# A change to a kernel

A Trainium2 kernel in Tile. Each change is traced through the code before it is run; then its result is given, and at the end why.

## The inputs

From the reference program:

~~~python
D_MODEL = 1024
BATCH = 1
SEQ = 512
DEPTH = 1
RET_HEADS = D_MODEL // 256
RET_QK_DIM = D_MODEL
RET_V_DIM = 2 * D_MODEL
RET_HEAD_QK = RET_QK_DIM // RET_HEADS
RET_HEAD_V = RET_V_DIM // RET_HEADS
RET_CHUNK = 128
ROPE_BASE = 10000.0
GN_EPS = 1e-5
CONV_DIM = D_MODEL
CONV_WIDTH = 31
LN_EPS = 1e-5
RMS_EPS = 1e-6
IN_SPLITS = (RET_QK_DIM, RET_QK_DIM, RET_V_DIM, RET_V_DIM, CONV_DIM, CONV_DIM, CONV_DIM, D_MODEL, D_MODEL)
IN_WIDTH = sum(IN_SPLITS)
MEM_LEN = 256
EPS = 1e-6
HEAD_DIM = 64
ATTN_WIDTH = D_MODEL // 2
ATTN_Q_HEADS = ATTN_WIDTH // HEAD_DIM
ATTN_KV_HEADS = 2
ATTN_REP = ATTN_Q_HEADS // ATTN_KV_HEADS
KV_WIDTH = ATTN_KV_HEADS * HEAD_DIM
WINDOW = 128
ATTN_BLOCK = 128
SGU_WIDTH = D_MODEL - ATTN_WIDTH
SGU_GROUP_DIM = 64
SGU_GROUPS = SGU_WIDTH // SGU_GROUP_DIM
SGU_CHUNK = 128
IN_WIDTH_2 = ATTN_WIDTH + 2 * KV_WIDTH + 2 * SGU_WIDTH
X_HEADS = 4
X_HEAD_DIM = D_MODEL // X_HEADS
N_GROUPS = 4
EXPERTS_PER_GROUP = 8
TOP_K = 2
MOE_BLOCK = 256
def setup_inputs(seed=0):
    out = dict(first_inputs(seed))
    for name, value in second_inputs(seed + 1).items():
        if name != "x":
            out[name + "_2"] = value
    return out
def setup_inputs(seed=0):
    import zlib
    import numpy as np
    out = dict(_drawn_inputs(seed))
    spreads = {}
    factors = {'conv_b': 4.25,
     'conv_ln_g': 4.19,
     'conv_ln_b': 8.0,
     'post_norm_g': 3.744,
     'q_norm_2': 2.953,
     'attn_sinks_2': 4.419,
     'sgu_norm_2': 4.14,
     'out_norm_sgu_2': 2.86,
     'norm_cross_2': 6.414,
     'norm_mem_2': 5.247,
     'cq_norm_2': 5.503,
     'ck_norm_2': 5.935,
     'norm_ffn_2': 8.0}
    for name, (base, spread) in spreads.items():
        noise = np.random.default_rng([zlib.crc32(name.encode()), seed]).standard_normal(out[name].shape)
        drawn = base * np.exp(spread * noise) if base else spread * noise
        out[name] = __import__('jax').numpy.asarray(drawn.astype(out[name].dtype))
    for name, factor in factors.items():
        out[name] = (out[name] * factor).astype(out[name].dtype)
    return out
~~~

## The kernel

This version passes the check below. Parts that the changes do not touch are left out, as marked.

~~~python
import math
from collections import deque
from contextlib import ExitStack
import numpy as np
import concourse.bass as bass
import concourse.tile as tile
from concourse import mybir
# ... lines 8 to 13 stand in the diff
AX = mybir.AxisListType
PSUM = bass.MemoryType.PSUM
DRAM = bass.MemoryType.DRAM
T, D = 512, 1024
KT = D // 128
NT = T // 128
TWO_PI = 2.0 * math.pi
PI_C1 = 6.28125
# ... lines 22 to 30 stand in the diff
    p = np.arange(128)
    c[:, C_ID:C_ID + 128] = np.eye(128)
    c[:, C_TRI:C_TRI + 128] = p[:, None] < p[None, :]
    c[:, C_SGU:C_SGU + 128] = p[:, None] <= p[None, :]
    kj = np.arange(256)
    dist = p[:, None] + 128 - kj[None, :]
    c[:, C_BAND:C_BAND + 256] = np.where((dist >= 0) & (dist < 128), 0.0, -3.0e38)
    c[:, C_IOTA:C_IOTA + 64] = np.arange(64)[None]
    c[:, C_FREQ] = (10000.0 ** (-np.arange(128) / 128)).astype(np.float32)
    c[:, C_M0] = p < 64
# ... lines 41 to 46 stand in the diff
    dec = np.zeros((4, 128, 512), np.float32)
    for h in range(4):
        lg = np.log1p(-np.exp2(-5.0 - h))
# ... lines 50 to 56 stand in the diff
    V_OFF[_n] = _o
    _o += _r
V_N = _o
R_SPEC = ["q_norm_2", "k_norm_2", "attn_sinks_2", "sgu_norm_2", "cq_norm_2"]
def layouts(inp):
    d = {}
    d["vec"] = np.ascontiguousarray(np.concatenate(
        [np.asarray(inp[n]).reshape(r, 128) for n, r in V_SPEC]).T)
    d["cwt"] = np.ascontiguousarray(np.asarray(inp["conv_w"])[0].reshape(31, KT, 128).transpose(2, 1, 0))
    d["sgwt"] = np.ascontiguousarray(np.asarray(inp["sgu_w_2"]).transpose(2, 0, 1))
    d["sgbt"] = np.ascontiguousarray(np.asarray(inp["sgu_b_2"]).T)
# ... lines 68 to 75 stand in the diff
        self.slots, self.i = [], 0
    def add(self, *tiles):
        self.slots.append(tiles)
    def next(self):
        self.i += 1
        t = [p.tile(shape, dtype, name=name) for p, name, shape, dtype in self.slots[(self.i - 1) % len(self.slots)]]
        return t if len(t) > 1 else t[0]
def build(tc, I, out):
    nc = tc.nc
    V, A, G, PE = nc.vector, nc.scalar, nc.gpsimd, nc.tensor
    es = ExitStack()
    def pool(name, **kw):
        return tc.tile_pool(name=name, bufs=kw.pop("bufs", 1), reuse_waits="tile", **kw)
    cp = es.enter_context(pool("const"))
    pps = ExitStack()
    pp = pps.enter_context(pool("psum", bufs=8, space=PSUM))
    dp = es.enter_context(tc.tile_pool(name="scratch", bufs=1, space=DRAM))
    sp = es.enter_context(pool("small", bufs=4))
    wp = es.enter_context(pool("wring"))
    def ps():
        return pp.tile([128, 512], F32, name="ps")
    psx = [ps]
    raws, wsp = Ring(), Ring()
    RAW, HALF = [128, 4, 512], [128, 1024]
    for j in range(3):
        raws.add((wp, f"raw{j}", RAW, F32))
    def wsp_add(*pn):
        wsp.add(*[(p, n, HALF, F32R) for p, n in pn])
    for j in range(4):
        wsp_add((wp, f"wh{j}"), (wp, f"wl{j}"))
    def mm(o, l, r, start, stop):
        PE.matmul(o, l, r, start=start, stop=stop)
    def mm3(o, ah, al, bh, bl, start, stop):
# ... lines 109 to 117 stand in the diff
            if bgq:
                bgq.popleft()()
    def wload(parts, k0, nk=4):
        r = raws.next()
        c = 0
        for ap in parts:
            n = ap.shape[1]
            nc.sync.dma_start(r[:, :nk, c:c + n],
# ... lines 126 to 134 stand in the diff
            r, n = wload(parts, k0)
            for s in range(2):
                yield k0 + 2 * s, *wsplit(r[:, 2 * s:2 * s + 2, :n], n), n
    def proj_b(parts, xh, xl, kt, nbg=0, nbanks=4):
        b = [ps() for _ in range(nbanks)]
        for k0, wh, wl, n in chunks(parts, kt):
            for m in range(nbanks):
                c = slice(m * 128, m * 128 + 128)
                for j in range(2):
                    k = k0 + j
                    mm3(b[m], wh[:, j, c], wl[:, j, c], xh[:, k, :], xl[:, k, :], k == 0, k == kt - 1)
            bg(nbg)
        return b
    def proj_a(parts, xh, xl, kt, nbg=0, tiles=NT):
        b = [ps() for _ in range(tiles)]
        for k0, wh, wl, n in chunks(parts, kt):
            for m in range(tiles):
                c = slice(m * 128, m * 128 + 128)
                for j in range(2):
                    k = k0 + j
                    mm3(b[m][:, :n], xh[:, k, c], xl[:, k, c], wh[:, j, :n], wl[:, j, :n], k == 0, k == kt - 1)
            bg(nbg)
        return b
    cst = cp.tile([128, C_N], F32, name="cst")
    G.dma_start(cst, I["cst"])
    ident = cst[:, C_ID:C_ID + 128]
    mhalf = cp.tile([128, 32], F32, name="mhalf")
    V.memset(mhalf, -0.5)
    onesf = cp.tile([128, 128], F32, name="onesf")
    V.memset(onesf, 1.0)
    def rstd(o, ss, n, eps):
        V.tensor_scalar(o, ss, 1.0 / n, eps, OP.mult, OP.add)
        w = o.shape[1]
        G.tensor_tensor(o, o, mhalf[:, :w], op=OP.pow)
    def transpose(o, i):
        PE.transpose(o, i, ident[:i.shape[0], :i.shape[0]])
# ... lines 171 to 185 left out
    def vcol(n, j):
        o = V_OFF[n] + j
        return vec[:, o:o + 1]
# ... lines 189 to 227 left out
        early.append(lambda k=k: ada(k))
        if k in (3, 4, 5, 6):
            early.append(lambda k=k: x_load(k - 3))
    def mem_proj(w):
        b = [ps() for _ in range(2)]
        for k0 in range(0, KT, 4):
# ... lines 234 to 237 left out
            for s in range(2):
                wh, wl = wsplit(r[:, 2 * s:2 * s + 2, :])
# ... lines 240 to 245 left out
    for nb in range(2):
        bk = mem_proj(I["w_ck_2"][:, nb * 512:nb * 512 + 512])
        kS = zp.tile([128, 2, 2, 256], F32, name="kS")
        ss = sp.tile([128, 4], F32, name="ssk")
        for m in range(2):
            for h in range(2):
                A.activation(junk[:, :256], bk[m][:, h * 256:h * 256 + 256], AF.Square,
                             accum_out=ss[:, 2 * m + h:2 * m + h + 1])
        rs = sp.tile([128, 4], F32, name="rsk")
# ... lines 255 to 268 left out
    for nb in range(2):
# ... lines 270 to 285 left out
    V.tensor_add(modc, modp[:, :16], vec[:, V_OFF["b_ada"]:V_OFF["b_ada"] + 16])
# ... lines 287 to 289 left out
    for k in range(KT):
# ... lines 291 to 293 left out
        h32 = zp.tile([128, T], F32, name="h32", bufs=2)
        A.activation(h32, b, AF.Identity, scale=msc[:, k:k + 1], bias=modc[:, k:k + 1])
# ... lines 296 to 322 left out
    def conv_half(hf):
# ... lines 324 to 328 left out
        for m in range(4):
# ... lines 330 to 333 left out
            st = {}
            def tap(j, k=k, ap=ap, st=st):
                if j == 0:
                    st["o"] = rp.tile([128, T], F32, name="cvo", bufs=2)
# ... lines 338 to 348 left out
    def transposes(h, y):
        yH = rp.tile([128, 4, T], F32R, name="yH")
        yL = rp.tile([128, 4, T], F32R, name="yL")
        for it in range(NT):
# ... lines 353 to 356 left out
            bb = b.rearrange("p (f t) -> p f t", f=4)
# ... lines 358 to 361 left out
        for nb in range(2):
# ... lines 363 to 372 left out
    for h in range(4):
# ... lines 374 to 402 left out
        for jt in range(NT):
# ... lines 404 to 422 left out
        for it in range(NT):
# ... lines 424 to 427 left out
            st = sp.tile([128, 6], F32, name="bnst")
# ... lines 429 to 431 left out
            rs = sp.tile([128, 1], F32, name="bnrs")
# ... lines 433 to 481 left out
        bgq.append(lambda k2=k2: ada_gate(k2))
    gcol = cp.tile([128, 8], F32, name="gcol")
# ... lines 484 to 487 left out
        V.tensor_add(gcol, b[:, :8], vec[:, V_OFF["b_ada"] + 16:V_OFF["b_ada"] + 24])
        V.tensor_mul(gcol, gcol, vec[:, V_OFF["post_norm_g"]:V_OFF["post_norm_g"] + 8])
# ... lines 490 to 514 left out
        A.activation(cv[k], cv[k], AF.Silu, scale=vcol("conv_ln_g", k), bias=vcol("conv_ln_b", k))
    cH = xp.tile([128, KT, T], F32R, name="cH")
    cL = xp.tile([128, KT, T], F32R, name="cL")
    for nb in range(2):
# ... lines 519 to 529 left out
    for nb in range(2):
# ... lines 531 to 542 left out
    lp = p4.enter_context(pool("late", side="right"))
    jk = lp.tile([128, 512], F32, name="jk")
    xi_ = [0]
    def xslot(shape, dtype=F32R):
        xi_[0] += 1
        return lp.tile(shape, dtype, name=f"X{(xi_[0] - 1) % 5}")
    two = {"gain": 0, "xs": 0}
    def alt(n, shape=(128, D)):
        two[n] += 1
        return lp.tile(list(shape), F32, name=f"{n}{two[n] % 2}")
    def gain(ap):
        g = alt("gain")
        G.dma_start(g, ap.to_broadcast([128, D]))
        return g
    def block(parts, kt=KT):
        return list(chunks(parts, kt))
    def tile_mm(ws, xh, xl, o):
        n = ws[0][3]
        kt = 2 * len(ws)
        for k0, wh, wl, _ in ws:
            for j in range(2):
                k = k0 + j
                mm3(o[:, :n], xh(k), xl(k), wh[:, j, :n], wl[:, j, :n], k == 0, k == kt - 1)
    def xtile(xs):
        xT = xslot([128, 2, KT, 128])
        for hf in range(2):
# ... lines 569 to 572 left out
            bb = b.rearrange("p (k t) -> p k t", k=4)
# ... lines 574 to 576 left out
    def norm_tile(x, g):
        xs = alt("xs")
        ss = sp.tile([128, 1], F32, name="ss1")
        A.activation(xs, x, AF.Square, accum_out=ss)
        rs = sp.tile([128, 1], F32, name="rs1")
        rstd(rs, ss, D, 1e-6)
        V.scalar_tensor_tensor(xs, x, rs, g, op0=OP.mult, op1=OP.mult)
        return xs
    gb = alt("gain")
    for nb in range(2):
# ... lines 587 to 590 left out
    xr = [lp.tile([128, D], F32, name=f"xr{m}") for m in range(NT)]
    ssy = sp.tile([128, NT, 2], F32, name="ssy", bufs=1)
    for nb in range(2):
        ws = block([I["w_out"][0, :, nb * 512:nb * 512 + 512]])
        s = slice(nb * 512, nb * 512 + 512)
        for m in range(NT):
# ... lines 597 to 600 left out
            if nb == 1:
                xi = alt("xs")
                G.dma_start(xi, I["x"][0, m * 128:(m + 1) * 128, :])
                s1 = sp.tile([128, 1], F32, name="ss1")
                V.tensor_add(s1, ssy[:, m, 0:1], ssy[:, m, 1:2])
                rs = sp.tile([128, 1], F32, name="rs1")
# ... lines 607 to 615 left out
    def pmm():
        return pq.tile([128, 512], F32, name="pmm", bufs=3)
    def psc():
        return pq.tile([128, 512], F32, name="psc", bufs=2)
    def ptr():
        return pq.tile([128, 512], F32, name="ptr", bufs=2)
    def ppv():
        return pq.tile([128, 512], F32, name="ppv", bufs=1)
# ... lines 624 to 633 left out
    def bc(ap, n):
        return ap.unsqueeze(2).to_broadcast([128, ap.shape[1], n])
    W2 = I["w_in_2"]
    xT = []
    for m in range(NT):
        xs = norm_tile(xr[m], g_mix)
# ... lines 640 to 642 left out
    ws = block([W2[:, 512:768]])
    def xk(m):
        return (lambda k: xT[m][:, 0, k, :]), (lambda k: xT[m][:, 1, k, :])
    def head_norm(b, nh, g, o, perm):
        A.activation(jk[:, :nh * 64], b, AF.Square)
        ss = sp.tile([128, 8], F32, name="ss8")[:, :nh]
        V.tensor_reduce(ss, jk[:, :nh * 64].rearrange("p (h d) -> p h d", h=nh), AX.X, OP.add)
        rs = sp.tile([128, 8], F32, name="rs8")[:, :nh]
# ... lines 651 to 666 left out
    ws = block([W2[:, :512]])
    at = []
    sinkp = sink.rearrange("p (s j) -> p j s", s=2)
    for m in range(NT):
# ... lines 671 to 680 left out
        bb = bt.rearrange("p (j t) -> p j t", j=4)
# ... lines 682 to 728 left out
    ws = block([W2[:, 768:1280]])
    us = []
    for m in range(NT):
        b = pmm()
        tile_mm(ws, *xk(m), b)
        u = ap_.tile([128, 512], F32, name=f"u{m}")
        A.activation(u, b, AF.Gelu_apprx_tanh)
        us.append(u)
    ws = block([W2[:, 1280:1792]])
    g_out = alt("gain")
    G.dma_start(g_out, I["onorm"].to_broadcast([128, D]))
    mT = []
    for m in range(NT):
        b = pmm()
        tile_mm(ws, *xk(m), b)
        vg = ap_.tile([128, 512], F32, name="qn")
        A.activation(vg, b, AF.Gelu_apprx_tanh)
        ss = sp.tile([128, 1], F32, name="ss1")
        A.activation(jk, vg, AF.Square, accum_out=ss)
        rs = sp.tile([128, 1], F32, name="rs1")
        rstd(rs, ss, 512, 1e-6)
        V.scalar_tensor_tensor(vg, vg, rs, sgn, op0=OP.mult, op1=OP.mult)
        bo = ppv()
        for g in range(8):
            mm(bo[:, g * 64:g * 64 + 64], sgw[:, g, :], vg[:, g * 64:g * 64 + 64], True, True)
        sg = ap_.tile([128, 8, 64], F32, name="qj")
        V.tensor_add(sg, bo.rearrange("p (g d) -> p g d", g=8), bc(sgb, 64))
        sg = sg.rearrange("p g d -> p (g d)")
        V.tensor_mul(sg, sg, us[m])
        ss = sp.tile([128, 2], F32, name="ss2")
        A.activation(jk, at[m], AF.Square, accum_out=ss[:, 0:1])
        A.activation(jk, sg, AF.Square, accum_out=ss[:, 1:2])
        rs = sp.tile([128, 2], F32, name="rs2")
        rstd(rs, ss, 512, 1e-6)
        xs = alt("xs")
# ... lines 764 to 771 stand in the diff
                b = pmm()
                tile_mm(ws, lambda k: xTs(m, 0, k), lambda k: xTs(m, 1, k), b)
                V.tensor_add(xr[m][:, s], b, xr[m][:, s])
    out_proj(I["w_out_2"], lambda m, l, k: mT[m][:, l, k, :])
    p5.close()
    p5 = ExitStack()
    ap_ = p5.enter_context(pool("crs"))
    p6 = ExitStack()
    op_ = p6.enter_context(pool("ot", side="right"))
    kT = ap_.tile([128, 4, 2, 256], F32, name="kT")
    nc.sync.dma_start(kT.rearrange("p h d m -> p (h d m)"), kscr)
    vS = ap_.tile([128, 2, D], F32, name="vS")
    nc.sync.dma_start(vS.rearrange("p a b -> p (a b)"), vscr)
    cqg = ap_.tile([128, 256], F32, name="cqg")
    G.dma_start(cqg, I["rows"][:, 648:].to_broadcast([128, 256]))
    g_crs = gain(I["norm_cross_2"].unsqueeze(0))
    xT = []
    for m in range(NT):
        xs = norm_tile(xr[m], g_crs)
        xT.append(xtile(xs))
    oT = []
    for nb in range(2):
        ws = block([I["w_cq_2"][:, nb * 512:nb * 512 + 512]])
        for m in range(NT):
            b = pmm()
            tile_mm(ws, *xk(m), b)
            ss = sp.tile([128, 2], F32, name="ss2")
            for h in range(2):
                A.activation(jk[:, :256], b[:, h * 256:h * 256 + 256], AF.Square, accum_out=ss[:, h:h + 1])
            rs = sp.tile([128, 2], F32, name="rs2")
            rstd(rs, ss, 256, 1e-6)
            qn = ap_.tile([128, 512], F32, name="qn", bufs=2)
# ... lines 804 to 815 left out
            nm = sp.tile([128, 2], F32, name="nm2")
            V.tensor_reduce(nm, bs.rearrange("p (h t) -> p h t", h=2), AX.X, OP.max)
            V.tensor_scalar(nm, nm, -0.0625, None, OP.mult)
            P = ap_.tile([128, 2, 256], F32, name="P", bufs=2)
            sm = sp.tile([128, 2], F32, name="sm2")
            for h in range(2):
                A.activation(P[:, h], bs[:, h * 256:h * 256 + 256], AF.Exp, bias=nm[:, h:h + 1], scale=0.0625,
                             accum_out=sm[:, h:h + 1])
            V.reciprocal(sm, sm)
            for h in range(2):
                V.tensor_scalar(P[:, h], P[:, h], sm[:, h:h + 1], None, OP.mult)
# ... lines 827 to 830 left out
            PT = ap_.tile([128, 512], F32, name="PT", bufs=2)
            V.tensor_copy(PT, bt)
            bo = ppv()
            for h in range(2):
                for dt in range(2):
                    c = slice((2 * h + dt) * 128, (2 * h + dt) * 128 + 128)
                    f0 = (2 * nb + h) * 256 + dt * 128
                    for q in range(2):
                        mm(bo[:, c], vS[:, q, f0:f0 + 128], PT[:, (h * 2 + q) * 128:(h * 2 + q) * 128 + 128],
                           q == 0, q == 1)
            bb = bo.rearrange("p (k t) -> p k t", k=4)
            if nb == 0:
                o = op_.tile([128, 2, 4, 128], F32R, name=f"oT{m}")
            else:
                o = xslot([128, 2, 4, 128])
            oT.append(o)
            A.copy(o[:, 0], bb)
            V.tensor_sub(o[:, 1], bb, o[:, 0].bitcast(F32))
# ... lines 849 to 1022 stand in the diff
        hd = mp.tile([128, 576], F32R, name="hd", bufs=2)
# ... lines 1024 to 1087 stand in the diff
    pl = mp.tile([128, NT, 1], F32, name="pl")
    mt2 = mp.tile([128, NT, 34], F32, name="mt2")
    t32 = mp.tile([128, NT, 32], F32, name="t32")
    V.tensor_copy(mt2, meta)
    _, (nv,) = nc.values_load_multi_w_load_instructions(nblk[0:1, 0:1], min_val=0, max_val=T * 2 // CAP)
    with tc.For_i(0, nv, 1):
        V.tensor_scalar(sel, npre[:, :32], jt, None, OP.is_le)
# ... lines 1095 to 1117 stand in the diff
def kernel(**inputs):
    import concourse.bacc as _bacc
    from concourse.bass_utils import run_bass_kernel_spmd as _run
    nc = _bacc.Bacc("TRN2", target_bir_lowering=False, num_devices=1)
    data = {name: np.ascontiguousarray(inputs[name]) for name in _INS}
    data.update(layouts(inputs))
    data["cst"], data["dec"] = const_tables()
    arrays, args = {}, {}
    for name, a in data.items():
        arrays[f"in_{name}_dram"] = a
        args[name] = nc.dram_tensor(f"in_{name}_dram", a.shape, mybir.dt.from_np(a.dtype), kind="ExternalInput").ap()
    out = nc.dram_tensor("out_0_dram", (T + CAP, D), F32, kind="ExternalOutput").ap()
    with tile.TileContext(nc) as tc:
        build(tc, args, out)
    r = _run(nc, [arrays], core_ids=[0])
    return r.results[0]["out_0_dram"][:T].reshape(1, T, D)
~~~

## The check

Each version is built for the chip and then run in the instruction-level simulator with its race detector on. The run must end, and the outputs must be finite and agree with the reference within bounds. A version can fail by a data race, a semaphore race, a deadlock, NaN or inf, wrong values, a read of memory that it has not written, or a refusal by the build. The simulator fills memory that was never written with NaN and refuses most reads of bytes that still belong to an earlier tile. Tile gives a tile its slot at its first write; tiles of one tag take their slots in the order in which the code first writes them, while other ready work may be reordered; a deadlock over slots is found when the kernel is built.

## Change 1, to the kernel above

~~~diff
--- before.py
+++ after.py
@@ -8,6 +8,7 @@
 F32 = mybir.dt.float32
 F32R = mybir.dt.float32r
 I32 = mybir.dt.int32
+BF16 = mybir.dt.bfloat16
 U32 = mybir.dt.uint32
 AF = mybir.ActivationFunctionType
 OP = mybir.AluOpType
@@ -22,9 +23,9 @@
 PI_C2 = round((TWO_PI - PI_C1) * 2.0 ** 19) / 2.0 ** 19
 PI_C3 = TWO_PI - PI_C1 - PI_C2
 PI_F = 3.1415925
-C_ID, C_TRI, C_SGU, C_BAND, C_IOTA, C_FREQ, C_M0, C_M1, C_RR, C_E32, C_PIX = (
-    0, 128, 256, 384, 640, 704, 705, 706, 708, 772, 804)
-C_N = 806
+C_ID, C_TRI, C_SGU, C_BAND, C_IOTA, C_FREQ, C_M0, C_M1, C_RR, C_E32, C_PIX, C_G32, C_PAD = (
+    0, 128, 256, 384, 640, 704, 705, 706, 708, 772, 804, 806, 838)
+C_N = 878
 CAP = 64
 def const_tables():
     c = np.zeros((128, C_N), np.float32)
@@ -41,6 +42,8 @@
     c[:, C_M1] = p >= 64
     c[:, C_RR:C_RR + 64] = (p[:, None] % 64) == np.arange(64)[None]
     c[:, C_E32:C_E32 + 32] = np.arange(32)[None]
+    c[:, C_G32:C_G32 + 32] = np.arange(32)[None] // 8
+    c[:, C_PAD + 4:C_PAD + 8] = -3.0e38
     c[:, C_PIX] = p
     c[:, C_PIX + 1] = 512 + p % 64
     i = np.arange(512)[None, :] - p[:, None]
@@ -50,7 +53,7 @@
         dec[h] = np.where(i >= 0, np.exp(lg * np.maximum(i, 0)), 0.0) / 16.0
     return c, dec
 V_SPEC = [("pre_norm_g", 8), ("conv_b", 8), ("conv_ln_g", 8), ("conv_ln_b", 8), ("norm_mem_2", 8),
-          ("b_ada", 24), ("ck_norm_2", 2), ("c", 8), ("post_norm_g", 8)]
+          ("b_ada", 24), ("ck_norm_2", 2), ("c", 8), ("post_norm_g", 8), ("norm_ffn_2", 8)]
 V_OFF = {}
 _o = 0
 for _n, _r in V_SPEC:
@@ -68,8 +71,8 @@
     d["rows"] = np.concatenate([np.asarray(inp[n]).reshape(-1) for n in R_SPEC])[None]
     d["onorm"] = np.concatenate([np.asarray(inp["out_norm_attn_2"]), np.asarray(inp["out_norm_sgu_2"])])[None]
     d["wr"] = np.ascontiguousarray(np.concatenate(
-        [np.asarray(inp["w_router_group_2"])] + list(np.asarray(inp["w_router_expert_2"])), 1)
-        .reshape(KT, 128, 36).transpose(1, 0, 2))
+        [np.asarray(inp["w_router_group_2"]), np.zeros((D, 4), np.float32)] + list(np.asarray(inp["w_router_expert_2"])), 1)
+        .reshape(KT, 128, 40).transpose(1, 0, 2))
     return d
 class Ring:
     def __init__(self):
@@ -109,9 +112,9 @@
         mm(o, al, bh, start, False)
         mm(o, ah, bl, False, False)
         mm(o, ah, bh, False, stop)
-    def split(hi, lo, src):
+    def split(hi, lo, src, E=V):
         A.copy(hi, src)
-        V.tensor_sub(lo, src, hi.bitcast(F32))
+        E.tensor_sub(lo, src, hi.bitcast(F32))
     bgq = deque()
     def bg(n):
         for _ in range(n):
@@ -126,9 +129,9 @@
                               ap[k0 * 128:(k0 + nk) * 128, :].rearrange("(k p) n -> p k n", p=128))
             c += n
         return r, c
-    def wsplit(src, n=512):
+    def wsplit(src, n=512, E=V):
         w = [t.rearrange("p (k n) -> p k n", k=2)[:, :, :n] for t in wsp.next()]
-        split(w[0], w[1], src)
+        split(w[0], w[1], src, E)
         return w
     def chunks(parts, kt):
         for k0 in range(0, kt, 4):
@@ -764,8 +767,8 @@
         V.scalar_tensor_tensor(xs[:, :512], at[m], rs[:, 0:1], g_out[:, :512], op0=OP.mult, op1=OP.mult)
         V.scalar_tensor_tensor(xs[:, 512:], sg, rs[:, 1:2], g_out[:, 512:], op0=OP.mult, op1=OP.mult)
         mT.append(xtile(xs))
-    def out_proj(w, xTs):
-        for nb in range(2):
+    def out_proj(w, xTs, halves=(0, 1)):
+        for nb in halves:
             s = slice(nb * 512, nb * 512 + 512)
             ws = block([w[:, s]])
             for m in range(NT):
@@ -849,174 +852,279 @@
     p5.close()
     mp = es.enter_context(pool("moe"))
     pre = es.enter_context(pool("pre"))
-    out_proj(I["w_co_2"], lambda m, l, k: oT[(k // 4) * 4 + m][:, l, k % 4, :])
-    p6.close()
-    wr = alt("gain", (128, KT, 36))
+    trib = cp.tile([128, 256], BF16, name="trib")
+    V.tensor_copy(trib[:, :128], cst[:, C_TRI:C_TRI + 128])
+    V.tensor_copy(trib[:, 128:], onesf)
+    wr = alt("gain", (128, KT, 40))
     G.dma_start(wr, I["wr"])
+    for k in range(KT):
+        V.tensor_scalar(wr[:, k, :], wr[:, k, :], vcol("norm_ffn_2", k), None, OP.mult)
+    iota32 = cst[:, C_E32:C_E32 + 32]
+    hm = []
+    def mt_(name, *shape, dtype=F32):
+        return mp.tile([128, *shape], dtype, name=name)
+    def bcm(ap, n):
+        return ap[:, None, :].to_broadcast([128, NT, n])
+    lg = mt_("lg", NT, 40)
+    v8 = mt_("v8", NT, 8)
+    i8 = mt_("i8", NT, 8, dtype=U32)
+    gi = mt_("gi", NT, 3)
+    el = mt_("el", NT, 32)
+    w8 = mt_("w8", NT, 8)
+    j8 = mt_("j8", NT, 8, dtype=U32)
+    o2 = mt_("o2", NT, 32)
+    Mb = mt_("Mb", NT, 32, dtype=BF16)
+    pre_ = mt_("pre", NT, 32, dtype=BF16)
+    pm1 = mt_("pm1", NT, 32)
+    pm = mt_("pm", NT, 32)
+    g_ffn = gain(I["norm_ffn_2"].unsqueeze(0))
     zero = alt("xs")
     V.memset(zero[:64], 0.0)
     G.dma_start(out[T:T + 64, :], zero[:64])
-    g_ffn = gain(I["norm_ffn_2"].unsqueeze(0))
-    hm = []
-    iota32 = cst[:, C_E32:C_E32 + 32]
-    blg = ppv()
-    for m in range(NT):
-        nc.scalar.dma_start(out[m * 128:m * 128 + 128, :], xr[m])
-        xs = norm_tile(xr[m], g_ffn)
-        h = xslot([128, 2, D])
-        split(h[:, 0], h[:, 1], xs)
-        hm.append(h)
+    rt = [{} for m in range(NT)]
+    NE = 4
+    iota64 = cst[:, None, C_IOTA:C_IOTA + 64].to_broadcast([128, NE, 64])
+    def one_hot(o, m, places, E=V):
+        ne = places.shape[1]
+        E.tensor_tensor(o[:, m, :ne], iota64[:, :ne], bc(places, 64), OP.is_equal)
+    def r_norm(m):
+        x = xr[m]
+        nc.scalar.dma_start(out[m * 128:m * 128 + 128, :], x)
+        xs = alt("xs")
+        ss = sp.tile([128, 1], F32, name="ss1")
+        A.activation(xs, x, AF.Square, accum_out=ss)
+        rt[m].update(xs=xs, ss=ss)
+    def r_transpose(m):
+        x = xr[m]
         h32 = mp.tile([128, KT, 128], F32, name="OH", bufs=2)
         for hf in range(2):
             b = ptr()
             for j in range(4):
                 k = hf * 4 + j
-                transpose(b[:, j * 128:j * 128 + 128], xs[:, k * 128:k * 128 + 128])
+                transpose(b[:, j * 128:j * 128 + 128], x[:, k * 128:k * 128 + 128])
             bb = b.rearrange("p (k t) -> p k t", k=4)
-            if hf:
-                A.copy(h32[:, 4:, :], bb)
-            else:
-                V.tensor_copy(h32[:, :4, :], bb)
+            A.copy(h32[:, hf * 4:hf * 4 + 4, :], bb)
+        rt[m].update(h32=h32)
+    def r_rstd(m):
+        rt[m]["rs"] = sp.tile([128, 1], F32, name="rs1")
+        rstd(rt[m]["rs"], rt[m]["ss"], D, 1e-6)
+    def r_scale(m, E=V):
+        rs = rt[m]["rs"]
+        E.scalar_tensor_tensor(rt[m]["xs"], xr[m], rs, g_ffn, op0=OP.mult, op1=OP.mult)
+    def r_high(m):
+        h = xslot([128, 2, D])
+        A.copy(h[:, 0], rt[m]["xs"])
+        hm.append(h)
+    def r_low(m, E=V):
+        E.tensor_sub(hm[m][:, 1], rt[m]["xs"], hm[m][:, 0].bitcast(F32))
+    def r_logits(m):
+        b = psc()
         for k in range(KT):
-            mm(blg[:, m * 36:m * 36 + 36], h32[:, k, :], wr[:, k, :], k == 0, k == KT - 1)
-    def mt_(name, *shape, dtype=F32):
-        return mp.tile([128, *shape], dtype, name=name)
-    def bcm(ap, n):
-        return ap[:, None, :].to_broadcast([128, NT, n])
-    lg = mt_("lg", NT, 36)
-    V.tensor_copy(lg, blg[:, :NT * 36].rearrange("p (m c) -> p m c", m=NT))
-    g8 = mt_("g8", NT, 8)
-    V.memset(g8, -3.0e38)
-    V.tensor_copy(g8[:, :, :4], lg[:, :, :4])
-    v8 = mt_("v8", NT, 8)
-    i8 = mt_("i8", NT, 8, dtype=U32)
-    for m in range(NT):
-        V.max(v8[:, m], g8[:, m])
-        V.max_index(i8[:, m], v8[:, m], g8[:, m])
-    gi = mt_("gi", NT, 2)
-    V.tensor_copy(gi[:, :, 0], i8[:, :, 0])
-    oh = mt_("ohg", NT, 4)
-    V.tensor_tensor(oh, bcm(iota32[:, :4], 4), bc(gi[:, :, 0], 4), OP.is_equal)
-    ex = mt_("ex", NT, 4)
-    V.tensor_sub(ex, lg[:, :, :4], bc(v8[:, :, 0], 4))
-    A.activation(ex, ex, AF.Exp)
-    el = mt_("el", NT, 32)
-    e4 = el.rearrange("p m (g e) -> p m g e", g=4)
-    V.tensor_mul(e4, lg[:, :, 4:].rearrange("p m (g e) -> p m g e", g=4), oh.unsqueeze(3).to_broadcast([128, NT, 4, 8]))
-    V.tensor_scalar(oh, oh, 1.0, 3.0e38, OP.subtract, OP.mult)
-    V.tensor_add(e4, e4, oh.unsqueeze(3).to_broadcast([128, NT, 4, 8]))
-    w8 = mt_("w8", NT, 8)
-    j8 = mt_("j8", NT, 8, dtype=U32)
-    for m in range(NT):
+            mm(b[:, :40], rt[m]["h32"][:, k, :], wr[:, k, :], k == 0, k == KT - 1)
+        rt[m].update(b=b)
+    def r_choice(m):
+        l = lg[:, m]
+        V.scalar_tensor_tensor(l, rt[m]["b"][:, :40], rt[m]["rs"], cst[:, C_PAD:C_PAD + 40], op0=OP.mult, op1=OP.add)
+        V.max(v8[:, m], l[:, :8])
+        V.max_index(i8[:, m], v8[:, m], l[:, :8])
+        V.tensor_copy(gi[:, m, 2:3], i8[:, m, :1])
+        V.tensor_scalar(el[:, m], cst[:, C_G32:C_G32 + 32], gi[:, m, 2:3], -3.0e38, OP.not_equal, OP.mult)
+        V.tensor_add(el[:, m], el[:, m], l[:, 8:])
         V.max(w8[:, m], el[:, m])
         V.max_index(j8[:, m], w8[:, m], el[:, m])
-    V.tensor_copy(gi, j8[:, :, :2])
-    M = mt_("M", NT, 32)
-    o2 = mt_("o2", NT, 32)
-    V.tensor_tensor(M, bcm(iota32, 32), bc(gi[:, :, 0], 32), OP.is_equal)
-    V.tensor_tensor(o2, bcm(iota32, 32), bc(gi[:, :, 1], 32), OP.is_equal)
-    Mb = mt_("Mb", NT, 32)
-    V.tensor_add(Mb, M, o2)
-    b = ppv()
+        V.tensor_copy(gi[:, m, :2], j8[:, m, :2])
+        V.tensor_scalar(o2[:, m], iota32, gi[:, m, 1:2], None, OP.is_equal)
+        V.scalar_tensor_tensor(Mb[:, m], iota32, gi[:, m, 0:1], o2[:, m], op0=OP.is_equal, op1=OP.add)
+        if m == 0:
+            V.tensor_copy(pre_[:, m], Mb[:, m])
+        elif m < NT - 1:
+            V.tensor_add(pre_[:, m], pre_[:, m - 1], Mb[:, m])
+    def r_place(m):
+        b = psc()
+        if m:
+            mm(b[:, :32], trib[:, 128:], pre_[:, m - 1], True, False)
+        mm(b[:, :32], trib[:, :128], Mb[:, m], m == 0, True)
+        rt[m].update(p=b)
+    def r_place2(m):
+        V.scalar_tensor_tensor(pm1[:, m], rt[m]["p"][:, :32], 1.0, Mb[:, m], op0=OP.add, op1=OP.mult)
+        V.tensor_scalar(pm[:, m], pm1[:, m], 1.0, None, OP.subtract)
+    def oTs(m, l, k):
+        return oT[(k // 4) * 4 + m][:, l, k % 4, :]
+    out_proj(I["w_co_2"], oTs, (0,))
+    ws = block([I["w_co_2"][:, 512:]])
+    k = raws.i % 3
+    for n in ("pre0", "pre1"):
+        raws.add((pre, n, RAW, F32))
+    raws.slots, raws.i = [raws.slots[j] for j in (3, 4, k, (k + 1) % 3, (k + 2) % 3)], 0
+    k = wsp.i % 6
+    wsp.slots, wsp.i = wsp.slots[k:] + wsp.slots[:k], 0
+    wsp_add((lp, "xs1"), (lp, "gain1"))
+    pieces = []
+    for e in range(33):
+        w1 = [("w1", e, c) for c in range(4)] if e < 32 else []
+        w3 = [("w3", e, c) for c in range(4)] if e < 32 else []
+        w2 = [("w2", e - 1, c) for c in range(4)] if e else []
+        pieces += w1 + (w2 + w3 if e == 31 else w3[:2] + w2[:2] + w3[2:] + w2[2:])
+    split_of, raw_of = {}, {}
+    def piece_load(i):
+        n, e, c = pieces[i]
+        r = raws.next()
+        w = I[n + "_2"][e]
+        if n == "w2":
+            r = r.rearrange("p (k a) b -> p k (a b)", k=2)
+            nc.sync.dma_start(r, w[c * 128:c * 128 + 256, :].rearrange("(p k) n -> p k n", p=128))
+            for j in range(2):
+                raw_of[i + j] = r[:, j, :].rearrange("p (k n) -> p k n", k=2)
+        else:
+            nc.sync.dma_start(r, w[c * 256:c * 256 + 512, :].rearrange("(p k) n -> p k n", p=128))
+            for j in range(2):
+                raw_of[i + j] = r[:, 2 * j:2 * j + 2, :]
+    def piece_hi(i):
+        split_of[i] = [t.rearrange("p (k n) -> p k n", k=2) for t in wsp.next()]
+        A.copy(split_of[i][0], raw_of[i])
+    def piece_lo(i, E):
+        E.tensor_sub(split_of[i][1], raw_of[i], split_of[i][0].bitcast(F32))
+    for i in (0, 2, 4):
+        piece_load(i)
+    EN = mybir.EngineType
+    p8 = ExitStack()
+    p8.enter_context(tc.manual_schedule(engines={EN.PE, EN.DVE, EN.Activation, EN.Pool}))
     for m in range(NT):
-        for q in range(m + 1):
-            mm(b[:, m * 32:m * 32 + 32], cst[:, C_TRI:C_TRI + 128] if q == m else onesf, Mb[:, q], q == 0, q == m)
-    pm1 = mt_("pm1", NT, 32)
-    V.scalar_tensor_tensor(pm1, b[:, :NT * 32].rearrange("p (m e) -> p m e", m=NT), 1.0, Mb, op0=OP.add, op1=OP.mult)
-    pm = mt_("pm", NT, 32)
-    V.tensor_scalar(pm, pm1, 1.0, None, OP.subtract)
+        b = pmm()
+        tile_mm(ws, lambda k: oTs(m, 0, k), lambda k: oTs(m, 1, k), b)
+        V.tensor_add(xr[m][:, 512:], b, xr[m][:, 512:])
+        if m:
+            r_low(m - 1, V if m < 3 else G)
+        if m < 3:
+            r_norm(m)
+            r_rstd(m)
+            if m < 2:
+                piece_hi(m)
+                piece_lo(m, G)
+            r_scale(m)
+            r_high(m)
+    r_transpose(0)
+    r_norm(3)
+    r_rstd(3)
+    r_scale(3, G)
+    r_transpose(1)
+    r_logits(0)
+    piece_hi(2)
+    piece_lo(2, G)
+    r_choice(0)
+    r_transpose(2)
+    r_logits(1)
+    r_choice(1)
+    r_high(3)
+    r_low(3, G)
+    r_transpose(3)
+    r_place(0)
+    r_place2(0)
+    r_logits(2)
+    piece_hi(3)
+    r_place(1)
+    r_place2(1)
+    OH0 = mp.tile([128, NT, NE, 64], F32R, name="OH", bufs=2)
+    for m in range(2):
+        one_hot(OH0, m, pm[:, m, :NE])
+    piece_lo(3, G)
+    piece_hi(4)
+    piece_lo(4, G)
+    piece_hi(5)
+    r_choice(2)
+    r_logits(3)
+    r_place(2)
+    r_choice(3)
+    r_place2(2)
+    r_place(3)
+    one_hot(OH0, 2, pm[:, 2, :NE])
+    r_place2(3)
+    one_hot(OH0, 3, pm[:, 3, :NE])
+    piece_lo(5, V)
+    p6.close()
+    ex = mt_("ex", NT, 4)
+    ge = mt_("ge", NT)
     gs = mt_("gs", NT)
-    V.tensor_reduce(gs, ex, AX.X, OP.add)
-    ge = mt_("ge", NT)
-    V.tensor_sub(ge, w8[:, :, 1], w8[:, :, 0])
-    A.activation(ge, ge, AF.Exp)
-    V.scalar_tensor_tensor(gs, ge, 1.0, gs, op0=OP.add, op1=OP.mult)
-    V.reciprocal(gs, gs)
-    V.tensor_mul(ge, ge, gs)
     meta = mt_("meta", NT, 34)
-    for m in range(NT):
-        V.tensor_scalar(meta[:, m, 0:1], cst[:, C_PIX:C_PIX + 1], float(m * 128), None, OP.add)
-    V.memset(meta[:, :, 1:2], 1.0)
-    V.tensor_mul(M, M, bc(gs, 32))
-    V.tensor_mul(o2, o2, bc(ge, 32))
-    V.tensor_add(meta[:, :, 2:], M, o2)
-    b = ppv()
-    for m in range(NT):
-        mm(b[:32, :128], Mb[:, m], onesf, m == 0, m == NT - 1)
-    cnt = mp.tile([32, 128], F32, name="cnt")
-    V.tensor_copy(cnt, b[:32, :128])
-    exb = mp.tile([32, 128], F32, name="exb")
-    V.tensor_scalar(exb, cnt, float(CAP), None, OP.is_gt)
-    for j in range(2, T // CAP):
-        V.scalar_tensor_tensor(exb, cnt, float(j * CAP), exb, op0=OP.is_gt, op1=OP.add)
-    b = ppv()
-    mm(b[:, :33], exb, cst[:32, C_TRI:C_TRI + 33], True, True)
-    npre = mp.tile([128, 33], F32, name="npre")
-    V.tensor_copy(npre, b[:, :33])
-    nblk = mp.tile([128, 1], I32, name="nblk")
-    V.tensor_copy(nblk, npre[:, 32:33])
+    def gates():
+        V.tensor_sub(ex, lg[:, :, :4], bc(v8[:, :, 0], 4))
+        A.activation(ex, ex, AF.Exp)
+        V.tensor_sub(ge, w8[:, :, 1], w8[:, :, 0])
+        A.activation(ge, ge, AF.Exp)
+        V.tensor_reduce(gs, ex, AX.X, OP.add)
+        V.scalar_tensor_tensor(gs, ge, 1.0, gs, op0=OP.add, op1=OP.mult)
+        V.reciprocal(gs, gs)
+        V.tensor_mul(ge, ge, gs)
+        for m in range(NT):
+            V.tensor_scalar(meta[:, m, 0:1], cst[:, C_PIX:C_PIX + 1], float(m * 128), None, OP.add)
+        V.memset(meta[:, :, 1:2], 1.0)
+        V.tensor_sub(el, Mb, o2)
+        V.tensor_mul(el, el, bc(gs, 32))
+        V.tensor_mul(o2, o2, bc(ge, 32))
+        V.tensor_add(meta[:, :, 2:], el, o2)
     pps2.close()
     pps3 = ExitStack()
     pq3 = pps3.enter_context(pool("psum3", space=PSUM))
     def pget(n, bufs):
         return pq3.tile([128, 512], F32, name=n, bufs=bufs)
-    NE = 4
-    iota64 = cst[:, None, C_IOTA:C_IOTA + 64].to_broadcast([128, NE, 64])
-    def gather(places, metas, gcol, ne, xget):
-        OH = mp.tile([128, NT, NE, 64], F32R, name="OH", bufs=2)
-        for m in range(NT):
-            V.tensor_tensor(OH[:, m, :ne], iota64[:, :ne], bc(places[:, m], 64), OP.is_equal)
-        xg = [xget() for e in range(ne)]
-        for k in range(KT):
+    class Gather:
+        def __init__(self, places, metas, gcol, ne, xget, OH=None):
+            self.places, self.metas, self.gcol, self.ne, self.OH, self.k = places, metas, gcol, ne, OH, 0
+            self.xg = [xget() for e in range(ne)]
+        def start(self):
+            if self.OH is None:
+                self.OH = mp.tile([128, NT, NE, 64], F32R, name="OH", bufs=2)
+                for m in range(NT):
+                    one_hot(self.OH, m, self.places[:, m])
+        def step(self, n=1):
+            ne, OH = self.ne, self.OH
+            for k in range(self.k, self.k + n):
+                b = pget("pg", 2)
+                w = ne * 64
+                for l in range(2):
+                    for m in range(NT):
+                        c0 = k // 4 * 512
+                        mm(b[:, l * w:l * w + w], hm[m][:, l, c0 + k % 4:c0 + 512:4], OH[:, m, :ne], m == 0, m == NT - 1)
+                bb = b[:, :2 * w].rearrange("p (l e s) -> p e l s", l=2, e=ne)
+                for e in range(ne):
+                    o = self.xg[e][:, k, :].rearrange("p (l s) -> p l s", l=2)
+                    if e % 2:
+                        V.tensor_copy(o, bb[:, e])
+                    else:
+                        A.copy(o, bb[:, e])
+            self.k += n
+        def finish(self):
+            ne, OH = self.ne, self.OH
             b = pget("pg", 2)
-            w = ne * 64
-            for l in range(2):
+            for e in range(ne):
                 for m in range(NT):
-                    mm(b[:, l * w:l * w + w], hm[m][:, l, k * 128:k * 128 + 128], OH[:, m, :ne], m == 0, m == NT - 1)
-            bb = b[:, :2 * w].rearrange("p (l e s) -> p e l s", l=2, e=ne)
+                    mm(b[:64, e * 64:e * 64 + 34], OH[:, m, e, :].bitcast(F32), self.metas[:, m], m == 0, m == NT - 1)
+            bb = b[:64, :ne * 64].rearrange("p (e c) -> p e c", e=ne)
+            mg = mp.tile([64, NE], F32, name="mg", bufs=2)
             for e in range(ne):
-                o = xg[e][:, k, :].rearrange("p (l s) -> p l s", l=2)
-                if e % 4 == 3:
-                    V.tensor_copy(o, bb[:, e])
-                else:
-                    A.copy(o, bb[:, e])
-        b = pget("pg", 2)
-        for e in range(ne):
-            for m in range(NT):
-                mm(b[:64, e * 64:e * 64 + 34], OH[:, m, e, :].bitcast(F32), metas[:, m], m == 0, m == NT - 1)
-        bb = b[:64, :ne * 64].rearrange("p (e c) -> p e c", e=ne)
-        mg = mp.tile([64, NE], F32, name="mg", bufs=2)
-        for e in range(ne):
-            V.tensor_copy(mg[:, e:e + 1], bb[:, e, gcol + e:gcol + e + 1])
-        trash = cst[:64, C_PIX + 1:C_PIX + 2]
-        ix = mp.tile([64, NE], F32, name="ix", bufs=2)
-        V.tensor_scalar(ix[:, :ne], bb[:, :, 1], trash, None, OP.mult)
-        V.tensor_scalar(ix[:, :ne], ix[:, :ne], trash, -1.0, OP.subtract, OP.mult)
-        V.tensor_add(ix[:, :ne], ix[:, :ne], bb[:, :, 0])
-        ii = mp.tile([64, NE], I32, name="ii", bufs=2)
-        V.tensor_copy(ii[:, :ne], ix[:, :ne])
-        return xg, mg, ii
-    def up(w, x):
-        b = pget("pa", 3)
-        for k0 in range(0, KT, 4):
-            r = raws.next()
-            nc.sync.dma_start(r, w[k0 * 128:k0 * 128 + 512, :].rearrange("(k p) n -> p k n", p=128))
-            for s in range(2):
-                wh, wl = wsplit(r[:, 2 * s:2 * s + 2, :])
-                for j in range(2):
-                    k = k0 + 2 * s + j
-                    mm(b, x[:, k, :], wl[:, j, :], k == 0, False)
-                    mm(b, x[:, k, :], wh[:, j, :], False, k == KT - 1)
-        return b
-    def act(a1, a3):
-        aS = lp.tile([128, 2, 512], F32, name="gain0")
-        A.copy(aS[:, 0], a1)
-        V.tensor_copy(aS[:, 1], a3)
-        b = pget("ph", 1)
+                V.tensor_copy(mg[:, e:e + 1], bb[:, e, self.gcol + e:self.gcol + e + 1])
+            trash = cst[:64, C_PIX + 1:C_PIX + 2]
+            ix = mp.tile([64, NE], F32, name="ix", bufs=2)
+            V.tensor_scalar(ix[:, :ne], bb[:, :, 1], trash, None, OP.mult)
+            V.tensor_scalar(ix[:, :ne], ix[:, :ne], trash, -1.0, OP.subtract, OP.mult)
+            V.tensor_add(ix[:, :ne], ix[:, :ne], bb[:, :, 0])
+            ii = mp.tile([64, NE], I32, name="ii", bufs=2)
+            V.tensor_copy(ii[:, :ne], ix[:, :ne])
+            self.mg, self.ii = mg, ii
+    def up(b, x, k0, w):
+        for j in range(2):
+            k = k0 + j
+            mm(b, x[:, k, :], w[1][:, j, :], k == 0, False)
+            mm(b, x[:, k, :], w[0][:, j, :], False, k == KT - 1)
+    def down(yb, hd, f, w):
+        hb = [hd[:, l * 256 + f * 64:l * 256 + f * 64 + 128] for l in range(2)]
         for q in range(2):
-            for f in range(4):
-                c = (q * 4 + f) * 64
-                mm(b[:, c:c + 64], aS[:, q, f * 128:f * 128 + 128], cst[:, C_RR:C_RR + 64], True, True)
+            mm3(yb[q], hb[0], hb[1], w[0][:, q, :], w[1][:, q, :], f == 0, f == 3)
+    def add_parts(b, aS, q):
+        for f in range(4):
+            c = (q * 4 + f) * 64
+            mm(b[:, c:c + 64], aS[:, q, f // 2 * 256 + f % 2:f // 2 * 256 + 256:2], cst[:, C_RR:C_RR + 64], True, True)
+    def hidden(b):
         t = mp.tile([128, 256], F32, name="hs", bufs=2)
         A.activation(t, b[:, :256], AF.Silu)
         V.tensor_mul(t, t, b[:, 256:])
@@ -1024,64 +1132,126 @@
         split(hd[:, :256], hd[:, 256:512], t)
         A.copy(hd[:, 512:], t[:, :64])
         return hd
-    def down(w2, hd, gate, idx):
-        yb = [pget("py", 2) for _ in range(2)]
-        for k0 in range(0, 4, 2):
-            r = raws.next().rearrange("p (k a) b -> p k (a b)", k=2)
-            nc.sync.dma_start(r, w2[k0 * 128:k0 * 128 + 256, :].rearrange("(k p) n -> p k n", p=128))
-            for s in range(2):
-                wh, wl = wsplit(r[:, s, :].rearrange("p (k n) -> p k n", k=2))
-                f = k0 + s
-                hb = [hd[:, l * 256 + f * 64:l * 256 + f * 64 + 128] for l in range(2)]
-                for q in range(2):
-                    mm3(yb[q], hb[0], hb[1], wh[:, q, :], wl[:, q, :], f == 0, f == 3)
+    def combine(yb, gate, idx):
         y = lp.tile([128, D], F32, name="xs0")
         A.activation(y[:64, :512], yb[0][:64], AF.Copy, scale=gate)
-        A.activation(y[:64, 512:], yb[1][:64], AF.Copy, scale=gate)
+        V.tensor_scalar(y[:64, 512:], yb[1][:64], gate, None, OP.mult)
         G.indirect_dma_start(out=out, out_offset=bass.IndirectOffsetOnAxis(ap=idx[:, :1], axis=0),
                              in_=y[:64, :], in_offset=None, bounds_check=T + 63, oob_is_err=True,
                              compute_op=OP.add)
     xgs = Ring()
     for j in range(4):
         xgs.add((lp, f"xr{j}", [128, KT, 128], F32R))
-    def group(g):
-        return gather(pm[:, :, g * NE:g * NE + NE], meta, 2 + g * NE, NE, xgs.next)
+    def group(g, OH=None):
+        return Gather(pm[:, :, g * NE:g * NE + NE], meta, 2 + g * NE, NE, xgs.next, OH)
     p6 = ExitStack()
     pre2 = p6.enter_context(pool("pre2", side="right"))
-    k = raws.i % 3
-    for n in ("pre0", "pre1"):
-        raws.add((pre, n, RAW, F32))
     for n in ("q0", "q1"):
         raws.add((pre2, n, RAW, F32))
     raws.add((lp, "X0", RAW, F32))
-    raws.slots, raws.i = [raws.slots[j] for j in (3, 4, k, (k + 1) % 3, (k + 2) % 3, 5, 6, 7)], 0
-    wsp_add((lp, "xs1"), (lp, "gain1"))
-    nxt = group(0)
-    last = None
-    for g in range(32 // NE):
-        xg, mg, ii = nxt
-        for e in range(NE):
-            ee = g * NE + e
-            if e == 3 and g + 1 < 32 // NE:
-                nxt = group(g + 1)
-            x = xg[e]
-            a1 = up(I["w1_2"][ee], x)
-            if last is not None:
-                down(*last)
-            a3 = up(I["w3_2"][ee], x)
-            last = (I["w2_2"][ee], act(a1, a3), mg[:, e:e + 1], ii[:, e:e + 1])
-            if ee == 1:
-                assert raws.i == 10
+    grp = {0: group(0, OH0)}
+    grp[0].step(3)
+    st = [{} for e in range(32)]
+    late = {}
+    def after(i, d, f):
+        late.setdefault(i + d, []).append(f)
+    def prepare(i):
+        if i % 2 == 0:
+            if raws.i == 10 and len(raws.slots) == 8:
                 p6.close()
                 raws.slots, raws.i = [raws.slots[j] for j in (2, 3, 4, 7, 0, 1)], 0
                 xp2 = p6.enter_context(pool("xg2", side="right"))
+                k = wsp.i % len(wsp.slots)
+                wsp.slots, wsp.i = wsp.slots[k:] + wsp.slots[:k], 0
                 wsp_add((xp2, "wh7"), (xp2, "wl7"))
+                wsp.slots = wsp.slots[-1:] + wsp.slots[:-1]
                 xgs.add((xp2, "xg4", [128, KT, 128], F32R))
                 xgs.i = 4
-    down(*last)
+            piece_load(i)
+        piece_hi(i)
+        piece_lo(i, G if i % 3 == 2 and i < len(pieces) - 4 else V)
+    def s_copy1(e):
+        st[e]["aS"] = lp.tile([128, 2, 512], F32, name="gain0")
+        A.copy(st[e]["aS"][:, 0], st[e]["w1"])
+    def s_add1(e):
+        st[e]["b"] = pget("ph", 1)
+        add_parts(st[e]["b"], st[e]["aS"], 0)
+    def s_copy3(e):
+        V.tensor_copy(st[e]["aS"][:, 1], st[e]["w3"])
+    def s_add3(e):
+        add_parts(st[e]["b"], st[e]["aS"], 1)
+    def s_hidden(e):
+        st[e]["hd"] = hidden(st[e]["b"])
+    def s_combine(e):
+        g = grp[e // NE]
+        combine(st[e]["y"], g.mg[:, e % NE:e % NE + 1], g.ii[:, e % NE:e % NE + 1])
+    cnt = mp.tile([32, 128], F32, name="cnt")
+    exb = mp.tile([32, 128], F32, name="exb")
+    npre = mp.tile([128, 33], F32, name="npre")
+    nblk = mp.tile([128, 1], I32, name="nblk")
+    def blocks():
+        b = pget("pg", 2)
+        for m in range(NT):
+            mm(b[:32, :128], Mb[:, m], trib[:, 128:], m == 0, m == NT - 1)
+        V.tensor_copy(cnt, b[:32, :128])
+        V.tensor_scalar(exb, cnt, float(CAP), None, OP.is_gt)
+        for j in range(2, T // CAP):
+            V.scalar_tensor_tensor(exb, cnt, float(j * CAP), exb, op0=OP.is_gt, op1=OP.add)
+    def blocks_before():
+        b = pget("pg", 2)
+        mm(b[:, :33], exb, cst[:32, C_TRI:C_TRI + 33], True, True)
+        V.tensor_copy(npre, b[:, :33])
+        V.tensor_copy(nblk, npre[:, 32:33])
+    done, LEAD = 6, 4
+    for i, (n, e, c) in enumerate(pieces):
+        while done < len(pieces) and done < i + (LEAD if i < len(pieces) - 8 else 2):
+            prepare(done)
+            done += 1
+        g = grp[e // NE]
+        s_ = st[e]
+        if i in (1, 2):
+            g.step(2)
+        if i == 3:
+            g.step(1)
+            gates()
+        if i == 5:
+            g.finish()
+        if n != "w2":
+            if c == 0:
+                s_[n] = pget("pa", 3)
+            up(s_[n], g.xg[e % NE], 2 * c, split_of.pop(i))
+        else:
+            if c == 0:
+                s_["y"] = [pget("pg" if e == 31 else "py", 2) for _ in range(2)]
+            down(s_["y"], s_["hd"], c, split_of.pop(i))
+        raw_of.pop(i)
+        if c == 3:
+            if n == "w1":
+                after(i, 1, lambda e=e: s_copy1(e))
+                after(i, 2, lambda e=e: s_add1(e))
+            elif n == "w3":
+                d = (1, 2, 3) if e < 31 else (0, 0, 0)
+                after(i, d[0], lambda e=e: s_copy3(e))
+                after(i, d[1], lambda e=e: s_add3(e))
+                after(i, d[2], lambda e=e: s_hidden(e))
+            else:
+                after(i, 1 if e < 30 else (4 if e == 30 else 0), lambda e=e: s_combine(e))
+        if n == "w3" and e == 1 and c == 3:
+            after(i, 1, blocks)
+            after(i, 5, blocks_before)
+        if e % NE == 2 and n == "w3" and c == 3 and e < 28:
+            grp[e // NE + 1] = group(e // NE + 1)
+            after(i, 1, grp[e // NE + 1].start)
+        if e % NE == 3 and n != "w2" and e < 31:
+            after(i, 0, lambda e=e: grp[e // NE + 1].step())
+            if n == "w3" and c == 3:
+                after(i, 1, grp[e // NE + 1].finish)
+        for f in late.pop(i, ()):
+            f()
+    p8.close()
     jt = mp.tile([128, 1], F32, name="jt")
     V.memset(jt, 0.0)
-    cur = mp.tile([128, 4], F32, name="cur")
+    blk = mp.tile([128, 4], F32, name="cur")
     curi = mp.tile([128, 1], I32, name="curi")
     sel = mp.tile([128, 32], F32, name="sel")
     sl2 = mp.tile([128, 32], F32, name="sl2")
@@ -1095,23 +1265,43 @@
         V.tensor_scalar(sl2, npre[:, 1:33], jt, None, OP.is_gt)
         V.tensor_mul(sel, sel, sl2)
         V.tensor_mul(sl2, sel, iota32)
-        V.tensor_reduce(cur[:, 0:1], sl2, AX.X, OP.add)
+        V.tensor_reduce(blk[:, 0:1], sl2, AX.X, OP.add)
         V.tensor_mul(sl2, sel, npre[:, :32])
-        V.tensor_reduce(cur[:, 1:2], sl2, AX.X, OP.add)
-        V.tensor_sub(cur[:, 2:3], jt, cur[:, 1:2])
-        V.tensor_scalar(cur[:, 2:3], cur[:, 2:3], float(CAP), float(CAP + 1), OP.mult, OP.add)
-        V.tensor_copy(curi, cur[:, 0:1])
+        V.tensor_reduce(blk[:, 1:2], sl2, AX.X, OP.add)
+        V.tensor_sub(blk[:, 2:3], jt, blk[:, 1:2])
+        V.tensor_scalar(blk[:, 2:3], blk[:, 2:3], float(CAP), float(CAP + 1), OP.mult, OP.add)
+        V.tensor_copy(curi, blk[:, 0:1])
         V.tensor_mul(t32, pm1, bcm(sel, 32))
         V.tensor_reduce(pl[:, :, 0], t32, AX.X, OP.add)
-        V.tensor_scalar(pl[:, :, 0], pl[:, :, 0], cur[:, 2:3], None, OP.subtract)
+        V.tensor_scalar(pl[:, :, 0], pl[:, :, 0], blk[:, 2:3], None, OP.subtract)
         V.tensor_mul(t32, meta[:, :, 2:], bcm(sel, 32))
         V.tensor_reduce(mt2[:, :, 2], t32, AX.X, OP.add)
         V.tensor_scalar(jt, jt, 1.0, None, OP.add)
         ev = nc.sync.value_load(curi[0:1, 0:1], min_val=0, max_val=31)
-        x1, g1, i1 = gather(pl, mt2, 2, 1, xgs.next)
+        ga = Gather(pl, mt2, 2, 1, xgs.next)
+        ga.start()
+        ga.step(8)
+        ga.finish()
         w1, w3, w2 = (I[n][bass.ds(ev, 1)].rearrange("o k n -> (o k) n") for n in ("w1_2", "w3_2", "w2_2"))
-        hd = act(up(w1, x1[0]), up(w3, x1[0]))
-        down(w2, hd, g1[:, 0:1], i1[:, 0:1])
+        aS = lp.tile([128, 2, 512], F32, name="gain0")
+        b = pget("ph", 1)
+        for q, w in enumerate((w1, w3)):
+            a = pget("pa", 3)
+            for k0 in (0, 4):
+                r = raws.next()
+                nc.sync.dma_start(r, w[k0 * 128:k0 * 128 + 512, :].rearrange("(p k) n -> p k n", p=128))
+                for j in (0, 2):
+                    up(a, ga.xg[0], k0 + j, wsplit(r[:, j:j + 2, :]))
+            A.copy(aS[:, q], a)
+            add_parts(b, aS, q)
+        hd = hidden(b)
+        yb = [pget("py", 2) for _ in range(2)]
+        for f in (0, 2):
+            r = raws.next().rearrange("p (k a) b -> p k (a b)", k=2)
+            nc.sync.dma_start(r, w2[f * 128:f * 128 + 256, :].rearrange("(p k) n -> p k n", p=128))
+            for j in range(2):
+                down(yb, hd, f + j, wsplit(r[:, j, :].rearrange("p (k n) -> p k n", k=2)))
+        combine(yb, ga.mg[:, 0:1], ga.ii[:, 0:1])
     p6.close(); pps3.close(); p4.close(); es.close()
 _INS = ["x", "positions", "w_ada", "w_in", "w_ret_out", "w_conv_out", "w_out", "mem_2", "norm_mix_2", "w_in_2",
         "w_out_2", "norm_cross_2", "w_cq_2", "w_ck_2", "w_cv_2", "w_co_2", "norm_ffn_2", "w1_2", "w3_2", "w2_2"]
~~~

### Trace

1. Hunks, in order.
- Constants: BF16; C_G32 at 806, C_PAD at 838, C_N 878; `V_SPEC` gains norm_ffn_2; `wr` becomes 40 columns per k.
- `split`/`wsplit` take an engine; `out_proj` takes `halves`.
- Routing is rewritten per tile (psc, ptr, tags OH, xs, gain, X), under `manual_schedule` of PE, DVE, Activation and Pool.
- Expert weights become a list of pieces with explicit rings (raws, wsp, xgs).
- Gather becomes a class; the weight layout changes to `(p k) n`.
- Deferred work hangs on `late`; PSUM tags are pg 2, pa 3, ph 1, py 2.
- The overflow loop is recoded inline.

2. Do the constant columns fit? G32 is 806..837 and PAD is 838..877, so C_N = 878 is exact. PAD columns 4..7 hold -3.0e38, which matches the four zero columns put into `wr`. Group logits are l[:, :8], expert logits l[:, 8:], 32 wide.

3. Is the logit algebra kept? Raw x is transposed, `wr[:, k, :]` is scaled by `vcol("norm_ffn_2", k)` (partition p, feature 128k+p), and rs is applied in `r_choice`. That is x·rs·g·W. `vec`'s allocation is left out; its width and lifetime are not judged. el = (G32 != group)·(-3e38) + logits, finite in fp32. The `scalar_tensor_tensor` has one PSUM tensor, and the other is in SBUF; legal.

4. Does bf16 lose counts? Mb is 0 or 1, `pre_` at most 3, trib 0 or 1; all are exact, and products sum in fp32 PSUM. Place m adds ones·pre_[m-1] and tri·Mb[m]; for m=0 the start flag is `m == 0`. pm1 = (place+1)·Mb as before.

5. Feature permutation. A w1 load takes row 512a+4p+k; the gather takes `c0 + k % 4:c0 + 512:4`, which is 512a+4p+k%4. They agree; the last element is 3+4·127=511. For w2 the row is 128c+2p+k with c even, and `add_parts` takes f//2·256+f%2 with step 2: the same. Pairs: `w3[:2] + w2[:2]` keeps each even i and i+1 on one load, e=31 and e=32 included.

6. Could manual order deadlock on OH (2 slots)? Order is h32(0), h32(1), logits(0), h32(2), logits(1), h32(3), logits(2), OH0. Each third writer follows the logits that free its slot; OH0 takes h32(2)'s slot after `r_logits(2)`. Closed.

7. psc (2): logits0, logits1, place0, logits2, place1, logits3, place2, place3. choice0 precedes place0, choice1 precedes logits2, place2(0) precedes place1, choice2 precedes logits3, place2(1) precedes place2, choice3 precedes place3. No wait points to later code.

8. xs: tiles m=0 and m=2 share a tag; `r_low(0)` runs in trip m=1, before `r_norm(2)`. For m=3, `r_low(1)` runs in trip 2. rs1 has four buffers for four live values.

9. X ring. Four mixes, four mT, four cross tiles and four second-half oT make 16 calls, so hm takes X1..X4. X2 held oT[4], read in trip m=0, before `r_high(1)`. X3 and X4 follow likewise. X0 (oT[7]) is free for raws. Does X0 get hit as raw too early? Its load is piece 14, long after the projection.

10. raws. Pieces 0, 2, 4 take pre0, pre1 and the oldest raw; i=3. Pieces 6, 8 take the other raws, 10 q0, 12 q1, 14 X0, 16 pre0, 18 pre1; i=10. `prepare(20)` closes pre2, whose pieces 10..13 have been split already, and the new order [2,3,4,7,0,1] continues correctly. The replacement xg2 needs 4+4+4 KiB against 16 KiB.

11. wsp. After the block uses four of six slots, pieces 0 and 1 take the other two inside the m loop; piece 2 takes a block slot after m=3. Piece 6 takes xs1/gain1, whose routing readers are all earlier. Thereafter, up to piece 19, piece j=i+3 reuses j-7=i-4, consumed. At 20 the rotation uses 20%7=6, and wh7 is put first.

12. Group 0: three steps, then 2, 2, 1 at i=1, 2, 3, giving 8. Piece 1 needs k=2,3 and has 5 ready; piece 3 needs k=7 and has 8. gates run at i=3, finish at i=5, so meta is written before it is read.

13. Later groups: eight non-w2 pieces at e%4==3 give eight steps. Group 1 uses xg4, xr0, xr1, xr2; expert 2's last `up` precedes the first step at e=3. OH starts at e=2, w3 c3 plus 1.

14. Deferred order, base b per expert (2≤e<30): w1 b..b+3, copy1 b+4, add1 b+5, w3's c3 at b+9, copy3 b+10, add3 b+11, hidden b+12; down at b+18. ph is freed by hidden before the next add1 at b+17; gain0 by add3 before copy1 at b+16. First trip: hidden(0) at i=10, add1(1) at 13, down(0) at 14.

15. Last trip: w3(31) ends at b+11 with delays 0,0,0, so hidden precedes down at b+12. combine(30) is at b+11, combine(31) at the final i; no entry stays in `late`. y(31) uses pg, idle by then. Banks total 2+3+1+2=8.

16. GpSimd operands: `piece_lo`, `r_low` and `r_scale(3, G)` touch only SBUF, so the PSUM ban is respected. The Trainium skill does not say whether a GpSimd scalar_tensor_tensor is refused; nothing printed shows it is.

17. Space: cst grows 288 bytes and trib adds 512; the mp tiles shrink somewhat as g8, ohg and M go. The total cannot be formed from printed lines.

18. Overflow loop: loads use `(p k)`, `up` takes k0+j with `r[:, j:j+2, :]`, `down` takes f+j; consistent with step 5. `blocks` and `blocks_before` set npre and nblk before the loop.

19. Weighing: no fault follows. The riskiest access is the reuse of pre2's space by xg2 at piece 20, closed by splitting pieces 10..13 before `p6.close()`. Slot deadlock under manual order is the remaining worry, with steps 6 to 15 finding none. The forecast is a pass.

Verdict before the run: it passes the check (chance of passing: 77 in 100).

### Result

The version was refused by the build.

~~~text
ValueError: I-8339: Engine Pool is invalid for TensorScalarPtr instruction. Must be DVE. A scalar_tensor_tensor runs only on the Vector engine (DVE), and the compiler refuses the program. Use nc.vector.scalar_tensor_tensor
  line 1321, in kernel: build(tc, args, out)
  line 1009, in build: r_scale(3, G)
  line 913, in r_scale: E.scalar_tensor_tensor(rt[m]["xs"], xr[m], rs, g_ffn, op0=OP.mult, op1=OP.mult)
~~~

## Trying a fix

The build refuses one instruction: engine Pool is invalid for TensorScalarPtr, and a scalar_tensor_tensor runs only on the Vector engine. The message's chain is `build` line 1009, `r_scale(3, G)`, then line 913 in `r_scale`, `E.scalar_tensor_tensor(rt[m]["xs"], xr[m], rs, g_ffn, ...)`. Trips 0 to 2 call `r_scale(m)` and get the default `E=V`; only tile 3 passes `G`, a call that the change added. Step 16 of the trace checked that its operands avoid PSUM, but left the engine's support open. The repair can issue this operation on DVE at the same place. Giving the call its default engine does so and leaves the helper alone. The other printed calls handed `G`, in `r_low` and `piece_lo`, issue `tensor_sub`; every other printed `scalar_tensor_tensor` is issued on `V`.

~~~diff
--- before.py
+++ after.py
@@ -1007,5 +1007,5 @@
     r_norm(3)
     r_rstd(3)
-    r_scale(3, G)
+    r_scale(3)
     r_transpose(1)
     r_logits(0)
~~~

The refused instruction goes to DVE, as for tiles 0 to 2. In the manual order its `rs` comes from `r_rstd(3)` and its `xr[3]` from the `tensor_add` of trip m=3, both written before it, and `r_high(3)` reads it later, so no wait points forward. It adds no tile and no space. The build stopped early in routing, so a slot deadlock, a space overflow or another refusal in the later expert code may still be hidden; that is the main risk. Chance of passing: 73 in 100.

The patched version passed the check.

The run confirms the cause: with `r_scale(3)` the build accepts the program and the check passes, so the hidden slot or space faults that the forecast feared did not appear. The patched version was not run on a chip. The patch cures the fault for the check and gives up only the placing of tile 3's multiply on Pool; `r_low(3, G)` stays there. The parameter `E` of `r_scale` now has no caller that sets it.

## Why change 1 failed

The rule that decides the case comes from the message: a scalar_tensor_tensor is accepted on the Vector engine alone. Where the operands lie does not matter; all of them here are SBUF tiles, and only the engine is refused. Before the change the same arithmetic stood in `norm_tile` as `V.scalar_tensor_tensor`, with no engine argument that could move it.

On a chip. The build refuses this version, so no program exists and nothing reaches a chip.

The trace in hindsight. Step 16 went wrong. It named `r_scale(3, G)`, tested it only against the ban on PSUM for GpSimd, and then closed with "nothing printed shows it is". That is closing on the absence of a rule: SBUF operands say nothing about whether Pool accepts the instruction. Step 19 did not carry the doubt forward and named the reuse of space by xg2 instead.

The printed code gave a cue, though not the rule. Every other `scalar_tensor_tensor` printed is issued on V, while the printed compute calls on G are `tensor_tensor` and `tensor_sub`.

Two other counts were rechecked and stand. Step 10 counts xg2 as 4+4+4 KiB per partition: wh7, wl7 and xg4 are 4 KiB each. Step 8 counts four live values of rs1, and the calls of `r_rstd` for tiles 0 to 3 make four. The patched version passed with both unchanged.

To carry over. When a change gives a helper an engine argument, list every call with a non-default engine and check that the engine accepts that instruction, apart from whether it can reach the operands; on this builder a scalar_tensor_tensor must be on the Vector engine.
